# A change to a kernel

A Trainium2 kernel in raw Bass. Each change is traced through the code before it is run; then its result is given, and at the end why.

## The inputs

From the reference program:

~~~python
D_MODEL = 1024
BATCH = 1
SEQ = 512
DEPTH = 1
N_MIXERS = 4
N_SSD_LAYERS = (DEPTH + N_MIXERS - 1) // N_MIXERS
N_GLA_LAYERS = (DEPTH + N_MIXERS - 2) // N_MIXERS
N_RWKV_LAYERS = (DEPTH + N_MIXERS - 3) // N_MIXERS
N_S5_LAYERS = (DEPTH + N_MIXERS - 4) // N_MIXERS
DEEPNORM_ALPHA = (2 * DEPTH) ** 0.25
DEEPNORM_BETA = (8 * DEPTH) ** -0.25
LN_EPS = 1e-5
RMS_EPS = 1e-5
SSD_D_INNER = 2 * D_MODEL
SSD_HEAD_DIM = 64
SSD_N_HEADS = SSD_D_INNER // SSD_HEAD_DIM
SSD_N_GROUPS = 4
SSD_D_STATE = 128
SSD_CONV = 4
SSD_CHUNK = 64
SSD_CONV_DIM = SSD_D_INNER + 2 * SSD_N_GROUPS * SSD_D_STATE
SSD_IN_DIM = SSD_D_INNER + SSD_CONV_DIM + SSD_N_HEADS
GLA_N_HEADS = 4
GLA_D_K = D_MODEL // 2
GLA_D_V = D_MODEL
GLA_GATE_RANK = 16
GLA_TAU = 16.0
GLA_CHUNK = 64
GLA_IN_DIM = 2 * GLA_D_K + 2 * GLA_D_V + GLA_GATE_RANK
RWKV_HEAD_DIM = 64
RWKV_N_HEADS = D_MODEL // RWKV_HEAD_DIM
RWKV_DECAY_LORA = 64
RWKV_A_LORA = 64
RWKV_GATE_LORA = 160
RWKV_GN_EPS = 64e-5
TOP_K = 2
~~~

The reference program's inputs, by name, type and shape:

~~~text
x: float32 [1, 512, 1024]
c: float32 [1, 1024]
ada_w: float32 [1, 1024, 6144]
ada_b: float32 [1, 6144]
ln1_g: float32 [1, 1024]
ln1_b: float32 [1, 1024]
ln2_g: float32 [1, 1024]
ln2_b: float32 [1, 1024]
ssd_w_in: float32 [1, 1024, 5152]
ssd_conv_w: float32 [1, 4, 3072]
ssd_conv_b: float32 [1, 3072]
ssd_dt_bias: float32 [1, 32]
ssd_a_log: float32 [1, 32]
ssd_d: float32 [1, 32]
ssd_norm_g: float32 [1, 2048]
ssd_w_out: float32 [1, 2048, 1024]
gla_w_in: float32 [0, 1024, 3088]
gla_w_gate: float32 [0, 16, 512]
gla_b_gate: float32 [0, 512]
gla_norm_g: float32 [0, 1024]
gla_w_out: float32 [0, 1024, 1024]
rwkv_mu: float32 [0, 6, 1024]
rwkv_w_in: float32 [0, 3, 1024, 1024]
rwkv_w0: float32 [0, 1024]
rwkv_w_w1: float32 [0, 1024, 64]
rwkv_w_w2: float32 [0, 64, 1024]
rwkv_a0: float32 [0, 1024]
rwkv_w_a1: float32 [0, 1024, 64]
rwkv_w_a2: float32 [0, 64, 1024]
rwkv_w_g1: float32 [0, 1024, 160]
rwkv_w_g2: float32 [0, 160, 1024]
rwkv_k_k: float32 [0, 1024]
rwkv_k_a: float32 [0, 1024]
rwkv_r_k: float32 [0, 16, 64]
rwkv_gn_g: float32 [0, 1024]
rwkv_gn_b: float32 [0, 1024]
rwkv_w_out: float32 [0, 1024, 1024]
s5_w_in: float32 [0, 1024, 1024]
s5_a_re: float32 [0, 64, 64]
s5_a_im: float32 [0, 64, 64]
s5_log_dt: float32 [0, 64]
s5_b_re: float32 [0, 64, 64, 16]
s5_b_im: float32 [0, 64, 64, 16]
s5_c_re: float32 [0, 64, 16, 64]
s5_c_im: float32 [0, 64, 16, 64]
s5_d: float32 [0, 1024]
s5_w_glu: float32 [0, 1024, 2048]
s5_w_out: float32 [0, 1024, 1024]
moe_w_up: float32 [1, 16, 1024, 2048]
moe_w_down: float32 [1, 16, 1024, 1024]
router_w: float32 [1024, 16]
router_b: float32 [16]
~~~

## The kernel

This version passes the check below. Parts that the changes do not touch are left out, as marked.

~~~python
from contextlib import ExitStack
import numpy as np
import concourse.bass as bass
from concourse import mybir
F32 = mybir.dt.float32
F32R = mybir.dt.float32r
I32 = mybir.dt.int32
ALU = mybir.AluOpType
ACT = mybir.ActivationFunctionType
AX = mybir.AxisListType
ds = bass.ds
P = 128
D = 1024
T = 512
DC = D // P
# ... lines 16 to 21 left out
GW = DI // G
NTAP = 4
XBC = 2
NT = XBC + GW // P
ZT = GW // P
COL_X, COL_B, COL_C, COL_DT = DI, 2 * DI, 2 * DI + G * NS, 2 * DI + 2 * G * NS
E = 16
# ... lines 29 to 33 left out
CONSTS = 16
# ... lines 35 to 37 left out
ROWS = 2 * T
BLOCKS = ROUNDS * E
def build(nc, x, c, ada_w, ada_b, ln1_g, ln1_b, ln2_g, ln2_b, w_in, conv_w, conv_b, dt_bias, a_log,
          d_skip, norm_g, w_out, w_up, w_down, router_w, router_b, out):
    ctx = ExitStack()
    with ctx:
# ... lines 44 to 60 left out
        before = place(P)
# ... lines 62 to 65 left out
        modc = place(2 * DC)
# ... lines 67 to 75 left out
        earlier, later = (place(16).rearrange("p (e j) -> p e j", e=4) for _ in range(2))
        epsc = place(1)
        dtb = place(1)
        aneg = place(1)
        tok = place(TT * 96).rearrange("p (c s h) -> p c s h", c=TT, s=3)
        elast = place(HG * G * TT).rearrange("p (j n) -> p j n", j=HG)
        oacc = place(TT * D).rearrange("p (t n) -> p t n", t=TT)
# ... lines 83 to 89 left out
        both = place
        nblk_i = ctx.enter_context(nc.sbuf_tensor("nblk_i", [1, 2], I32))
        h2d = nc.dram_tensor("h2d", (T, D), F32).ap()
        ydram = nc.dram_tensor("ydram", (ROWS, D), F32).ap()
# ... lines 94 to 103 left out
        place = space(half, "ssd_r", 2 * DC * T + 4 * D + 2 * 4 * T + G * T + HG, F32R)
        hin = place(2 * DC * T).rearrange("p (s k t) -> p s k t", s=2, k=DC)
        wsplit = place(4 * D).rearrange("p (u s n) -> p u s n", u=2, s=2)
        ysplit = place(2 * 4 * T).rearrange("p (s k t) -> p s k t", s=2, k=4)
        acg = place(G * T).rearrange("p (g t) -> p g t", g=G)
# ... lines 109 to 114 stand in the diff
        bT = place(T)
        cT = place(T)
        conv = place(2 * T).rearrange("p (s t) -> p s t", s=2)
        yT = place(4 * T).rearrange("p (k t) -> p k t", k=4)
        btok = place(TT * NS).rearrange("p (c n) -> p c n", c=TT)
# ... lines 120 to 136 left out
        gtaps = place(5 * NT).rearrange("p (k j) -> p k j", k=5)
# ... lines 138 to 140 left out
        hraw = ada.rearrange("p s (h t) -> p (s h) t", h=2)
# ... lines 142 to 149 left out
        wlate = [hin[:, 0, 0:4, :].rearrange("p k t -> p (k t)").rearrange("p (s n) -> p s n", s=2),
                 acg.rearrange("p g t -> p (g t)").rearrange("p (s n) -> p s n", s=2)]
        wlast = [wsplit[:, 0], wsplit[:, 1], wlate[0], wlate[1]]
# ... lines 153 to 156 left out
        dtsplit = [ysplit[:, part, 0, 0:DC * 32].rearrange("p (k n) -> p k n", k=DC) for part in range(2)]
        rows = place(2 * P, m_at + 256).rearrange("p (s n) -> p s n", s=2)
        dtv = [place(T, m_at + 512 * (i + 1)) for i in range(5)]
# ... lines 160 to 177 left out
        first = [lnr[:, 0, :], lnr[:, 1, :], ring[4][:, 0:D], ring[5][:, 0:D]]
# ... lines 179 to 211 left out
        ps = ctx.enter_context(nc.psum_tensor("ps", [P, 8, 512], F32))
        bank = lambda i: ps[:, i, :]
# ... lines 214 to 216 left out
        ld_c, ld_small, ld_x, ld_wdt, ld_bg, ld_ln, ld_r, ld_out = sems("ld_c ld_small ld_x ld_wdt ld_bg ld_ln ld_r ld_out")
        s_const, s_cact, s_adaA, s_modp, s_rowp, s_rowc = sems("s_const s_cact s_adaA s_modp s_rowp s_rowc")
        s_xtp, s_hraw, s_hinh, s_hinl, s_hinv = sems("s_xtp s_hraw s_hinh s_hinl s_hinv")
        s_dth, s_dtl, s_dtp, s_dtv, s_pre, s_prea = sems("s_dth s_dtl s_dtp s_dtv s_pre s_prea")
        s_tokp, s_tok, s_el = sems("s_tokp s_tok s_el")
        s_uh, s_ul, s_unit = sems("s_uh s_ul s_unit")
        s_cv0, s_tap, s_cv, s_silu, s_gtap, s_zc, s_zs = sems("s_cv0 s_tap s_cv s_silu s_gtap s_zc s_zs")
# ... lines 224 to 231 left out
        ld_zero, s_first, s_h2f, s_x1p, s_pool = sems("ld_zero s_first s_h2f s_x1p s_pool")
# ... lines 233 to 243 left out
        x_bank = lambda k: 1 + k % 6
# ... lines 245 to 248 left out
        x_tile_bank = lambda g, i: (0, 1, 2, 6, 7, 1)[i] if isinstance(g, int) and g == 0 else i % 2
# ... lines 250 to 254 left out
        ctx.enter_context(nc.allow_non_contiguous_dma("columns of a few constants"))
        block = ctx.enter_context(nc.Block())
        def groups(run, body, last):
            with run.Fori(0, G - 1) as g:
# ... lines 259 to 264 stand in the diff
            return TU * g + (XU + i)
        def unit_x(g, i):
            return i if isinstance(g, int) and g == 0 else TU * g + (i - TU + XU + ZU)
        def unit_o(g, q, last):
            return TU * g + (XU + ZU + (0 if last else XU) + q)
        def moe_unit(b, i, first=False):
            return AHEAD + i if first else MU * b + (AHEAD + i - 4)
        part_slot = lambda i: (i + 2) % PARTS
        def moe_loads(b, i):
            return 16 * (MU // RING) * b + 16 * (i // RING)
        @block.sync
        def _(sp):
# ... lines 277 to 283 stand in the diff
                    sp.dma_start(adaA[k], adaA_v[:, k, 0:2 * D]).then_inc(ld_adaA[k], 16)
                else:
                    for n in range(2):
                        sp.dma_start(column_half(adaA[k], n), column_half(adaA_v[:, k, 0:2 * D], n)).then_inc((ld_adaA[k], ld_ada[1])[n], 16)
            w_v = w_in.rearrange("l (k p) n -> p (l k) n", p=P)
            def load_tile(u, slot, col):
                sp.wait_ge(s_ul, u - 1)
                sp.dma_start(stage[:, slot, :].rearrange("p (k n) -> p k n", k=DC), w_v[:, :, ds(col, P)]).then_inc(ld_u[slot], 16)
# ... lines 292 to 294 left out
            for i in range(NT):
                sp.dma_start(x_stage[i].rearrange("p (k n) -> p k n", k=DC), w_v[:, :, x_col(0, i):x_col(0, i) + P]).then_inc(x_ld[i], 16)
# ... lines 297 to 303 left out
            def mod_piece(k):
                if k == 2:
                    sp.wait_ge(s_silu, NT * G)
                elif k == 3:
                    sp.wait_ge(s_y, 4 * G)
                elif k == 4:
                    sp.wait_ge(s_ms, G)
                sp.dma_start(pieces[k], adaA_v[:, k, ds((G - 1) * D + 2 * D, D)]).then_inc(ld_adaA[k], 16)
            def last_turn():
                g = G - 1
                load_z = lambda i: load_tile(unit_z(g, i), i % 2, g * GW + i * P)
                def load_o(q):
                    sp.wait_ge(s_ul, unit_o(g, q, True) - 1)
# ... lines 317 to 404 left out
            final = sp.value_load(nblk_i[0:1, 1:2], min_val=E - 1, max_val=BLOCKS - 1)
# ... lines 406 to 427 left out
            sp.wait_ge(s_xgt, 2 * final + 2)
            sp.wait_ge(s_first, 1)
            for t in range(TT):
                if t == 1:
                    sp.wait_ge(s_hp, 2 * final + 4)
                elif t == 2:
                    sp.wait_ge(s_wl, moe_unit(final, MU))
                sp.dma_start(first[t], ydram[t * P:(t + 1) * P, :]).then_inc(ld_y[t], 16)
                sp.dma_start(second[t], ydram[T + t * P:T + (t + 1) * P, :]).then_inc(ld_y[t], 16)
                if t == 2:
                    sp.wait_ge(s_wl, moe_unit(final, MU + 1))
                    for i, row in enumerate((ln2_g, ln2_b)):
                        sp.dma_start(lnr2[:, i, :], row[0:1, :].broadcast_to([P, D])).then_inc(ld_ln, 16)
            for t in range(TT - 1):
                sp.wait_ge(s_sum, 2 * TT + t + 1)
                sp.dma_start(out[0, t * P:(t + 1) * P, :], first[t]).then_inc(ld_out, 16)
            for n in range(2):
                sp.wait_ge(s_done, n + 1)
                sp.dma_start(out[0, (TT - 1) * P:, n * 512:(n + 1) * 512], first[TT - 1][:, n * 512:(n + 1) * 512]).then_inc(ld_out, 16)
            sp.wait_ge(ld_out, 16 * (TT + 1))
        @block.gpsimd
        def _(pool):
            pool.memset(ones, 1.0).then_inc(s_const, 1)
            pool.memset(epsc, EPS).then_inc(s_const, 1)
            pool.memset(onep, 1.0).then_inc(s_const, 1)
            pool.iota(iota, pattern=[[1, P]], base=0, channel_multiplier=0, allow_small_or_imprecise_dtypes=True).then_inc(s_const, 1)
            pool.iota(tokc, pattern=[[P, TT]], base=-ROWS, channel_multiplier=1, allow_small_or_imprecise_dtypes=True).then_inc(s_const, 1)
            pool.wait_ge(s_const, 5)
            pool.memset(onep[:, 1:2], 0.0).then_inc(s_const, 1)
            sel_of = lambda out, op, base, pattern, cm: pool.affine_select(out=out, in_=ones[:, 0:out.free_size()], compare_op=op, fill=0.0, base=base, pattern=pattern, channel_multiplier=cm)
            sel_of(causal, ALU.is_ge, 0, [[1, P]], -1).then_inc(s_const, 1)
            sel_of(before, ALU.is_ge, -1, [[1, P]], -1).then_inc(s_const, 1)
            sel_of(ident, ALU.is_equal, 0, [[1, P]], -1).then_inc(s_const, 1)
            sel_of(gmask, ALU.is_ge, 0, [[-HG, G]], 1).then_inc(s_const, 1)
            sel_of(earlier, ALU.is_ge, -1, [[1, 4], [-1, 4]], 0).then_inc(s_const, 1)
            sel_of(later, ALU.is_ge, -1, [[-1, 4], [1, 4]], 0).then_inc(s_const, 1)
            pool.wait_ge(s_const, 10)
            pool.affine_select(out=gmask, in_=gmask, compare_op=ALU.is_ge, fill=0.0, base=HG - 1,
                               pattern=[[HG, G]], channel_multiplier=-1).then_inc(s_const, 1)
            pool.memset(halves[0:2, :], 1.0).then_inc(s_const, 1)
            pool.wait_ge(s_const, 14)
            pool.affine_select(out=halves[0:2, :], in_=halves[0:2, :], compare_op=ALU.is_ge, fill=0.0, base=0,
                               pattern=[[1, P]], channel_multiplier=-HD).then_inc(s_const, 1)
            pool.wait_ge(s_const, 15)
            pool.affine_select(out=halves[0:2, :], in_=halves[0:2, :], compare_op=ALU.is_ge, fill=0.0, base=HD - 1,
                               pattern=[[-1, P]], channel_multiplier=HD).then_inc(s_const, 1)
            def unit_low(u, slot, to=None):
                to = wsplit[:, slot] if to is None else to
                pool.wait_ge(s_uh, u + 1)
# ... lines 477 to 495 stand in the diff
                    pool.wait_ge(s_y, 4 * g + (h - 4) // 2 + 1)
                pool.tensor_tensor(ch[:, h % 4, :], cT[:, P:], ebc[:, h % 2, P:], ALU.mult).then_inc(s_ch, 1)
            def turn(g, last):
                heads_after = {1: (0, 1), 2: (2,), 3: (3,), 4: (4, 5), 5: (6, 7)}
                for i in range(TU - (XU if last else 0)):
                    unit_low(TU * g + (XU + i), i % 2, wlate[i - 6] if last and i >= 6 else None)
# ... lines 502 to 539 left out
            pool.wait_ge(ld_zero, 32)
# ... lines 541 to 548 left out
            final = pool.value_load(nblk_i[0:1, 1:2], min_val=E - 1, max_val=BLOCKS - 1)
# ... lines 550 to 560 left out
            pool.wait_ge(s_idxp, final + 2)
            pool.tensor_copy(tokl, idx[:, ds(final - 1, 2), 0]).then_inc(s_pool, 1)
# ... lines 563 to 567 left out
            pool.wait_ge(s_sel, final + 3)
# ... lines 569 to 572 left out
            pool.wait_ge(ld_sc, 16 * final)
            pool.sem_inc(s_first, 1)
            pool.wait_ge(s_wl, moe_unit(final + 1, 0) + 1)
            pool.sem_inc(s_ready, 1)
            for t in range(TT):
                pool.wait_ge(ld_y[t], 48)
                pool.tensor_tensor(x1[:, t, :], x1[:, t, :], first[t], ALU.add).then_inc(s_sum, 1)
                pool.wait_ge(s_sum, 2 * t + 1)
                pool.tensor_tensor(x1[:, t, :], x1[:, t, :], second[t], ALU.add).then_inc(s_sum, 1)
            for t in range(TT - 1):
                pool.wait_ge(s_nrm, TT + t + 1)
                pool.tensor_tensor(first[t], first[t], lnr2[:, 1, :], ALU.add).then_inc(s_sum, 1)
        @block.scalar
        def _(act):
            act.sem_inc(s_e, 1)
            act.dma_start(rows[0:96, 0, :], conv_w.rearrange("a k (j p) -> (a k j) p", p=P)).then_inc(ld_small, 16)
            act.dma_start(rows[96:120, 0, :], conv_b.rearrange("a (j p) -> (a j) p", p=P)).then_inc(ld_small, 16)
            act.dma_start(rows[0:16, 1, :], norm_g.rearrange("a (j p) -> (a j) p", p=P)).then_inc(ld_small, 16)
            act.dma_start(rows[16:24, 1, :], ln1_g.rearrange("a (j p) -> (a j) p", p=P)).then_inc(ld_small, 16)
            act.dma_start(rows[24:32, 1, :], ln1_b.rearrange("a (j p) -> (a j) p", p=P)).then_inc(ld_small, 16)
            act.dma_start(rows[32:48, 1, :], ada_b[:, 0:2 * D].rearrange("a (j p) -> (a j) p", p=P)).then_inc(ld_small, 16)
            act.dma_start(dsrow[0:2, :], d_skip.rearrange("a (j two) -> two (a j)", two=2)).then_inc(ld_small, 16)
            act.dma_start(dtb[0:32, :], dt_bias.rearrange("a h -> h a")).then_inc(ld_small, 16)
            act.dma_start(aneg[0:32, :], a_log.rearrange("a h -> h a")).then_inc(ld_small, 16)
            act.dma_start(wdt, w_in.rearrange("l (k p) n -> p (l k) n", p=P)[:, :, COL_DT:COL_DT + 32]).then_inc(ld_wdt, 16)
            act.wait_ge(ld_c, 16)
            act.activation(cact, ccol, ACT.Silu).then_inc(s_cact, 1)
            def unit_high(u, slot, nth):
                act.wait_ge(ld_u[slot], 16 * nth)
                act.wait_ge(s_unit, u - 1)
# ... lines 603 to 627 stand in the diff
                act.wait_ge(s_unit, unit_x(g, i) + 1)
                if i == 0:
                    act.wait_ge(s_gtap, 3 * g + 3)
                if i >= 2 or not (isinstance(g, int) and g == 0):
                    act.wait_ge(s_silu, NT * g + i - 1)
                act.activation(conv[:, i % 2, :], bank(x_tile_bank(g, i)), ACT.Identity, bias=gtaps[:, 4, i:i + 1],
                               scale=gtaps[:, 3, i:i + 1]).then_inc(s_cv0, 1)
            def silu(g, i):
                act.wait_ge(s_cv, NT * g + i + 1)
                to = bT if i == 0 else cT if i == 1 else xT[:, i - XBC, :]
                act.activation(to, conv[:, i % 2, :], ACT.Silu).then_inc(s_silu, 1)
            def zcopy(g, i):
                act.wait_ge(s_unit, unit_z(g, i) + 1)
                act.activation(yT[:, i, :], bank(i % 2), ACT.Identity).then_inc(s_zc, 1)
            def exps(g, h):
                act.wait_ge(s_seg, HG * g + h + 1)
                act.activation(seg[:, h % 2], seg[:, h % 2], ACT.Exp).then_inc(s_dec, 1)
                if h >= 2:
                    act.wait_ge(s_ch, HG * g + h - 1)
                act.activation(ebc[:, h % 2, :], bank(2 + h % 2), ACT.Exp).then_inc(s_e, 1)
# ... lines 648 to 652 left out
            def y_high(g, q):
                act.activation(ysplit[:, 0, q, :], yT[:, q, :], ACT.Identity, scale=gnd[:, 0, q:q + 1]).then_inc(s_yh, 1)
            def turn(g, last):
                turn_unit(g, 1)
                act.wait_ge(s_btr, g + 1)
                act.activation(btok, bank4(5), ACT.Identity).then_inc(s_btok, 1)
# ... lines 659 to 678 left out
                if not last:
                    conv0(g + 1, 0)
# ... lines 681 to 683 left out
                if not last:
                    silu(g + 1, 0)
                    conv0(g + 1, 1)
# ... lines 687 to 697 left out
                if not last:
                    conv0(g + 1, 2)
# ... lines 700 to 702 left out
                if not last:
                    conv0(g + 1, 3)
                    turn_unit(g, 9)
                if last:
                    act.wait_ge(s_abc, HG * G)
                    for i in (6, 7):
                        act.wait_ge(ld_u[i % 2], 16 * (TU // 2 * g + (2 + i // 2)))
                        act.activation(wlate[i - 6][:, 0, :], stage[:, i % 2, :], ACT.Identity).then_inc(s_uh, 1)
                else:
                    for i in (4, 5):
                        silu(g + 1, i - 2)
                        conv0(g + 1, i)
                        turn_unit(g, i + 6)
                    silu(g + 1, 4)
                    silu(g + 1, 5)
# ... lines 718 to 745 stand in the diff
            silu(0, 3)
# ... lines 747 to 752 stand in the diff
            def half_rows(h):
                act.wait_ge(s_h2t, h + 1)
                if h >= 4:
                    act.wait_ge(s_lg, h - 3)
                act.activation(preT[h % 4], bank4(turn_bank(h)), ACT.Identity).then_inc(s_h2tc, 1)
            def deviation(t):
                act.wait_ge(s_var1, t + 1)
                act.activation(rstd[:, t:t + 1], mv[:, t, 1:2], ACT.Sqrt, bias=epsc).then_inc(s_sd1, 1)
            def fold_diagonals():
# ... lines 762 to 764 left out
                for a, col in enumerate((rowa, rowb)):
                    for k in range(DC):
                        op = act.activation(diag[a][:, k, :], ident, ACT.Identity, scale=col[:, k:k + 1])
                    op.then_inc(s_diag, 1)
            def fold_copy(i):
                act.wait_ge(s_rws, 2 + i)
                n = i % 2
                act.activation(modr[:, 2 - i // 2, n * 512:(n + 1) * 512], bank(fold_bank[i]), ACT.Identity).then_inc(s_fold, 1)
            def normalise(t):
                act.wait_ge(s_shift, t + 1)
                act.wait_ge(s_h2t, TT + t + 1)
                act.activation(xt[:, t, :], xt[:, t, :], ACT.Identity, bias=shift[:, t:t + 1], scale=rstd[:, t:t + 1]).then_inc(s_nrm, 1)
            def high(b, i):
                act.wait_ge(ld_w[i % RING], moe_loads(b, i))
                if isinstance(b, int) and b == 1 and i < DC:
# ... lines 780 to 782 left out
                act.activation(wr[:, part_slot(i), 0, :], ring[i % RING], ACT.Identity).then_inc(s_wh, 1)
# ... lines 784 to 851 left out
            act.activation(lnr, lnr, ACT.Identity, scale=ALPHA).then_inc(s_fold, 1)
            moe_first()
            act.wait_ge(s_nblk, 1)
            final = act.value_load(nblk_i[0:1, 1:2], min_val=E - 1, max_val=BLOCKS - 1)
# ... lines 856 to 860 left out
            act.wait_ge(s_ye, final + 1)
            act.wait_ge(s_wu, moe_unit(final + 1, 1))
            act.activation(rows2[:, 0, :], yblk, ACT.Identity).then_inc(s_lasth, 1)
            for t in range(TT):
                act.wait_ge(s_var1, TT + t + 1)
                act.activation(rstd[:, t:t + 1], mv[:, t, 1:2], ACT.Sqrt, bias=epsc).then_inc(s_sd1, 1)
                if t < TT - 1:
                    act.wait_ge(s_shift, TT + t + 1)
                    act.activation(first[t], first[t], ACT.Identity, scale=rstd[:, t:t + 1]).then_inc(s_nrm, 1)
        @block.vector
        def _(dve):
            for s in (s_oacc, s_var, s_stu, s_adau, s_yl, s_bcu, s_ye):
                dve.sem_inc(s, 1)
            def xbc_taps(g):
                dve.tensor_copy(gtaps[:, :, 0:1], taps[:, :, ds(g + 16, 1)]).then_inc(s_gtap, 1)
                dve.tensor_copy(gtaps[:, :, 1:2], taps[:, :, ds(g + 20, 1)]).then_inc(s_gtap, 1)
                dve.tensor_copy(gtaps[:, :, 2:NT], taps[:, :, ds(4 * g, 4)]).then_inc(s_gtap, 1)
                dve.wait_ge(s_gtap, 3 * g + 3)
            dve.memset(acg.bitcast(F32), 0.0).then_inc(s_rowc, 1)
            dve.wait_ge(s_const, CONSTS)
            dve.tensor_copy(gmask[32:64, :], gmask[0:32, :]).then_inc(s_rowc, 1)
            dve.tensor_reduce(every8, ident.rearrange("p (a j) -> p j a", j=HG), AX.X, ALU.add).then_inc(s_rowc, 1)
            dve.wait_ge(s_rowc, 3)
            dve.tensor_copy(every8r, every8).then_inc(s_rowc, 1)
            dve.wait_ge(s_cact, 1)
            for k in range(DC - 1):
# ... lines 887 to 892 left out
                if k == DC - 3:
# ... lines 894 to 896 left out
                    dve.tensor_copy(taps, ps[:, 0, 0:120].rearrange("p (k j) -> p k j", k=5)).then_inc(s_rowc, 1)
                    dve.tensor_copy(normg32, ps[:, 0, 128:160]).then_inc(s_rowc, 1)
                    dve.tensor_copy(dskip, ps[:, 0, 192:208]).then_inc(s_rowc, 1)
                    dve.tensor_copy(own[:, 0], pairs4(ps[:, 0, 160:168])).then_inc(s_rowc, 1)
# ... lines 901 to 915 stand in the diff
                p = k // 2
                if k % 2 == 0:
                    dve.wait_ge(s_modp, p + 1)
                    dve.tensor_tensor(modc[:, 4 * p:4 * p + 4], ps[:, mod_bank(p), 224 + 4 * p:228 + 4 * p], modb[:, 4 * p:4 * p + 4], ALU.add).then_inc(s_rowc, 1)
# ... lines 920 to 931 stand in the diff
                    s = NTAP - 1 - k
                    if n:
                        dve.wait_ge(s_tap, 2 * (NT * g + i) + n)
                    op = dve.scalar_tensor_tensor(conv[:, i % 2, s:], ps[:, x_tile_bank(g, i), 0:T - s], gtaps[:, k, i:i + 1],
                                                  conv[:, i % 2, s:], ALU.mult, ALU.add)
                    op.then_inc(s_cv if n == 2 else s_tap, 1)
            def seg_head(g, h):
# ... lines 939 to 941 left out
                for k in range(TT):
                    a = gtok[:, k, 0, h:h + 1]
                    op = dve.tensor_scalar(seg[:, h % 2, k, :], ps[:, 2 + h % 2, k * P:(k + 1) * P], a, a, ALU.min, ALU.subtract)
# ... lines 945 to 959 left out
            def state_step(g, k):
                dve.wait_ge(s_st, 3 * g + k + 1)
                if k == 0:
                    dve.tensor_copy(state[:, 0, :], bank(5)).then_inc(s_stu, 1)
                else:
# ... lines 965 to 968 left out
                    dve.tensor_tensor(state[:, k, :], stmp, bank(5), ALU.add).then_inc(s_stu, 1)
# ... lines 970 to 974 left out
            def gate_row(g, n, b):
# ... lines 976 to 979 left out
                dve.scalar_tensor_tensor(row, bank(b), onep[:, ds(g, 1)], row, ALU.add, ALU.add).then_inc(s_bcu, 1)
# ... lines 981 to 994 left out
            def residual(n, t):
                cols = slice(n * 512, (n + 1) * 512)
                i = n * TT + t
                o, to = oacc[:, t, cols], xt[:, t, cols]
# ... lines 999 to 1021 left out
            def turn(g, last):
# ... lines 1023 to 1067 left out
                if not last:
                    xbc_tile(g + 1, 3)
# ... lines 1070 to 1073 left out
                if not last:
                    xbc_tile(g + 1, 4)
                    ada_piece(g, 2)
                    ada_piece(g, 3)
                    xbc_tile(g + 1, 5)
# ... lines 1079 to 1089 left out
                for n in range(0 if last else 2):
                    for t in range(TT):
                        if t < TT - 1:
                            dve.wait_ge(s_out, 6 * g + 3 * n + t + 1)
                        else:
                            dve.wait_ge(s_unit, unit_o(g, 2 * n + 1, last) + 1)
                        if n == 0 and t == 0:
                            dve.wait_ge(ld_zero, 32)
                        o = oacc[:, t, n * 512:(n + 1) * 512]
                        dve.scalar_tensor_tensor(o, bank(out_bank(t)), rstd4[:, t:t + 1], o, ALU.mult, ALU.add).then_inc(s_oacc, 1)
                        if n and t in (1, 2):
                            gate_row(g, t - 1, t - 1)
# ... lines 1102 to 1108 stand in the diff
                pre[0] += 1
# ... lines 1110 to 1119 stand in the diff
            step(dve.tensor_tensor(cv, cv, lv, ALU.add))
            step(dve.scalar_tensor_tensor(v, v, 0.0, cv, ALU.max, ALU.add))
            dve.wait_ge(s_dtv, 1)
            dve.tensor_scalar(cv, v, aneg[0:32, :], None, ALU.mult).then_inc(s_dtv, 1)
            dve.wait_ge(s_dtv, 2)
# ... lines 1125 to 1130 left out
            step(dve.tensor_tensor(ev.rearrange("p (c t) -> p c t", t=P), acum3[:, :, P - 1:P].broadcast_to([32, TT, P]), acum3, ALU.subtract))
            dve.wait_ge(s_prea, 6)
            dve.tensor_tensor(ysplit[32:64, 0, 1, :], stk[0:32], ysplit[0:32, 0, 1, :].bitcast(F32), ALU.subtract).then_inc(s_dtv, 2)
            xbc_tile(0, 1)
            dve.wait_ge(s_prea, 7)
            step(dve.tensor_tensor(stk[64:96], ev, v, ALU.mult))
            xbc_tile(0, 2)
            xbc_tile(0, 3)
            xbc_tile(0, 4)
# ... lines 1140 to 1142 left out
            xbc_tile(0, 5)
            dve.wait_ge(s_tok, 2)
            groups(dve, lambda g: turn(g, False), lambda g: turn(g, True))
            def scale(t):
# ... lines 1147 to 1154 left out
            def low(b, i):
                dve.wait_ge(s_wh, moe_unit(b, i) + 1)
                dve.tensor_tensor(wr[:, part_slot(i), 1, :], ring[i % RING], wr[:, part_slot(i), 0, :].bitcast(F32), ALU.subtract).then_inc(s_wl, 1)
# ... lines 1158 to 1314 left out
            final = dve.value_load(nblk_i[0:1, 1:2], min_val=E - 1, max_val=BLOCKS - 1)
# ... lines 1316 to 1333 left out
            def finish(t):
                dve.wait_ge(s_var1, TT + t + 1)
                dve.wait_ge(s_sum, 2 * t + 2)
                link(dve.scalar_tensor_tensor(two(first[t]), ps[:, row_bank[t]:row_bank[t] + 2, :], mv[:, t, 0:1], two(lnr2[:, 0, :]), ALU.subtract, ALU.mult))
                dve.wait_ge(s_sd1, TT + t + 1)
                dve.reciprocal(rstd[:, t:t + 1], rstd[:, t:t + 1]).then_inc(s_shift, 1)
                if t == TT - 1:
                    dve.wait_ge(s_shift, 2 * TT)
                    for n in range(2):
                        cols = slice(n * 512, (n + 1) * 512)
                        dve.scalar_tensor_tensor(first[t][:, cols], first[t][:, cols], rstd[:, t:t + 1], lnr2[:, 1, cols], ALU.mult, ALU.add).then_inc(s_done, 1)
# ... lines 1345 to 1351 left out
        def _(pe):
            mm = nc.tensor.matmul
            pe.wait_ge(s_const, CONSTS)
            def x_chunk(k):
                for t in range(TT):
                    op = nc.tensor.transpose(ps[:, x_bank(k), t * P:(t + 1) * P], oacc[:, t, k * P:(k + 1) * P], ident)
                op.then_inc(s_xtp, 1)
            pe.wait_ge(ld_small, 16 * 9)
            nc.tensor.transpose(ps[:, 0, 0:120], rows[0:120, 0, :], ident[0:120, 0:120]).then_inc(s_rowp, 1)
            nc.tensor.transpose(ps[:, 0, 128:176], rows[0:48, 1, :], ident[0:48, 0:48]).then_inc(s_rowp, 1)
            mm(ps[:, 0, 192:208], halves[0:2, :], dsrow[0:2, :], start=True, stop=True).then_inc(s_rowp, 1)
# ... lines 1363 to 1365 left out
            pe.wait_ge(s_rowc, 9)
            for p in range(4):
                if p == 0:
                    pe.wait_ge(s_adaA, DC)
                elif p >= 2:
                    pe.wait_ge(s_adaA, DC + 1)
                    pe.wait_ge(s_rowc, 9 + p - 1)
# ... lines 1373 to 1378 stand in the diff
                        col, j = 224 + 2 * a + k + 2 * p, a * DC + k
                        op = mm(ps[:, mod_bank(p), col:col + 1], accA[:, j * P:(j + 1) * P], ones[:, 0:1], start=True, stop=True)
                op.then_inc(s_modp, 1)
            def parts(slot, k, n):
# ... lines 1383 to 1399 stand in the diff
                tile(unit_x(g, i), i % 2, bank(x_tile_bank(g, i)))
            def z_tile(g, i):
                if i >= 2:
                    pe.wait_ge(s_zc, ZT * g + i - 1)
                elif i == 0:
                    pe.wait_ge(s_xw, 3 * g + 1)
                else:
# ... lines 1407 to 1421 stand in the diff
            for j in range(HG):
                op = mm(ps[:, 4, j * 16:(j + 1) * 16], every8r[:, j:j + 1].broadcast_to([P, P]), acl[:, :, P - 1], start=True, stop=True)
            op.then_inc(s_tokp, 1)
            pe.wait_ge(s_pre, 10)
# ... lines 1426 to 1432 stand in the diff
                mm(bank(2 + h % 2), every8r[:, h:h + 1].broadcast_to([P, P]),
                   acg[:, ds(g, 1), :].rearrange("p a t -> p (a t)"), start=True, stop=True).then_inc(s_abc, 1)
            def state_sum(g, k):
                pe.wait_ge(s_xw, 3 * g + k + 1)
                if k == 0:
# ... lines 1438 to 1440 left out
                mm(bank(5), btok[:, k, :], xw[:, k, :], start=True, stop=True).then_inc(s_st, 1)
            def y_pair(g, q):
# ... lines 1443 to 1449 left out
                for k in range(TT):
                    for hh in range(2):
                        h = 2 * q + hh
                        o = ps[hh * HD:(hh + 1) * HD, 6 + q % 2, k * P:(k + 1) * P]
                        op = mm(o, xdt[:, k, h * HD:(h + 1) * HD], mh[:, h % 4, k, :], start=True, stop=(k == 0))
                        if k:
                            op = mm(o, state[:, k - 1, h * HD:(h + 1) * HD], ch[:, h % 4, (k - 1) * P:k * P], start=False, stop=True)
                op.then_inc(s_y, 1)
            def mod_piece(k):
                pe.wait_ge(ld_adaA[k], 16 * 2)
                for n in range(2):
                    op = mm(bank(2 + n), cact[:, k:k + 1].broadcast_to([P, P]), pieces[k][:, n * 512:(n + 1) * 512], start=(k == 0), stop=(k == DC - 1))
# ... lines 1462 to 1465 left out
            def project(n, t):
# ... lines 1467 to 1473 left out
                for kk in range(2):
                    if t == 0:
                        pe.wait_ge(s_ul, unit_o(G - 1, 2 * n + kk, True) + 1)
                    part = wlast[2 * n + kk]
                    for k2 in range(2):
# ... lines 1479 to 1481 left out
                        wh, wl = (part[:, s, k2 * 512:(k2 + 1) * 512] for s in range(2))
# ... lines 1483 to 1563 left out
            def turn(g, last):
# ... lines 1565 to 1621 left out
                for q in range(0 if last else OU):
# ... lines 1623 to 1626 left out
                    wh, wl = parts(q % 2, 2, 512)
# ... lines 1628 to 1678 left out
            def down(u, j, first_bank, rows):
                slot = part_slot(j)
# ... lines 1681 to 1782 left out
            final = pe.value_load(nblk_i[0:1, 1:2], min_val=E - 1, max_val=BLOCKS - 1)
# ... lines 1784 to 1830 left out
~~~

## The check

Each version is built for the chip and then run in the instruction-level simulator with its race detector on. The run must end, and the outputs must be finite and agree with the reference within bounds. A version can fail by a data race, a semaphore race, a deadlock, NaN or inf, wrong values, a read of memory that it has not written, or a refusal by the build. The simulator fills memory that was never written with NaN and refuses most reads of bytes that still belong to an earlier tile.

## Change 1, to the kernel above

~~~diff
--- before.py
+++ after.py
@@ -109,6 +109,9 @@
         every8r = place(HG)
         place = space(half, "ssd", 23724, F32)
         stage = place(2 * D).rearrange("p (u n) -> p u n", u=2)
+        def open_part(i, s):
+            return ysplit[:, s, 2:4, :].rearrange("p k t -> p (k t)") if i % 3 == 2 else wsplit[:, i % 3, s, :]
+        modcol = lambda k, a: modc[:, 4 * (k // 2) + 2 * a + k % 2:4 * (k // 2) + 2 * a + k % 2 + 1]
         x_stage = [stage[:, 0, :], stage[:, 1, :]] + [modr[:, i, :] for i in range(4)]
         adaA_at = place.top[0]
         xT = place(4 * T).rearrange("p (k t) -> p k t", k=4)
@@ -259,6 +262,7 @@
                 body(g)
             last(G - 1)
         ZU, XU, OU = ZT, NT, 4
+        POOL_LOWS = 6
         TU = ZU + XU + OU
         assert XU % 2 == 0 and TU % 2 == 0 and ZU % 2 == 0
         def unit_z(g, i):
@@ -277,7 +281,7 @@
             sp.dma_start(ccol, c.rearrange("a (p k) -> p (a k)", k=DC)).then_inc(ld_c, 16)
             adaA_v = ada_w.rearrange("l (p k) n -> p (l k) n", k=DC)
             for k in range(DC):
-                if k == DC - 2:
+                if k == DC - 1:
                     for t in range(TT):
                         sp.dma_start(oacc[:, t, :], x[0, t * P:(t + 1) * P, :]).then_inc(ld_x, 16)
                 if k < DC - 1:
@@ -477,19 +481,18 @@
                 pool.tensor_tensor(to[:, 1, :], stage[:, slot, :], to[:, 0, :].bitcast(F32), ALU.subtract).then_inc(s_ul, 1)
             def open_low(i):
                 pool.wait_ge(s_uh, i + 1)
-                pool.tensor_tensor(wsplit[:, i % 2, 1, :], x_stage[i], wsplit[:, i % 2, 0, :].bitcast(F32), ALU.subtract).then_inc(s_ul, 1)
+                pool.tensor_tensor(open_part(i, 1), x_stage[i], open_part(i, 0).bitcast(F32), ALU.subtract).then_inc(s_ul, 1)
             pool.wait_ge(s_dth, 1)
             pool.tensor_tensor(dtsplit[1], wdt, dtsplit[0].bitcast(F32), ALU.subtract).then_inc(s_dtl, 1)
-            for k in range(0, DC, 2):
+            open_low(0)
+            for k in range(POOL_LOWS):
+                pool.wait_ge(s_hraw, k + 1)
                 pool.wait_ge(s_hinh, k + 1)
                 pool.tensor_tensor(hin[:, 1, k, :], hraw[:, k % 4, :], hin[:, 0, k, :].bitcast(F32), ALU.subtract).then_inc(s_hinl, 1)
-                if k == 4:
-                    open_low(0)
-            open_low(1)
+            for i in range(1, XU):
+                open_low(i)
             pool.wait_ge(s_xtp, DC)
             pool.memset(oacc, 0.0).then_inc(s_const, 1)
-            for i in range(2, XU):
-                open_low(i)
             def decayed_c(g, h):
                 pool.wait_ge(s_e, HG * g + h + 2)
                 if h >= 4:
@@ -603,25 +606,19 @@
                 act.activation(wsplit[:, slot, 0, :], stage[:, slot, :], ACT.Identity).then_inc(s_uh, 1)
             def open_high(i):
                 act.wait_ge(x_ld[i], 16)
-                if i >= 2:
-                    act.wait_ge(s_unit, i - 1)
-                act.activation(wsplit[:, i % 2, 0, :], x_stage[i], ACT.Identity).then_inc(s_uh, 1)
+                if i >= 3:
+                    act.wait_ge(s_unit, i - 2)
+                act.activation(open_part(i, 0), x_stage[i], ACT.Identity).then_inc(s_uh, 1)
             act.wait_ge(ld_wdt, 16)
             act.activation(dtsplit[0], wdt, ACT.Identity).then_inc(s_dth, 1)
-            act.wait_ge(ld_small, 16 * 9)
-            act.activation(aneg[0:32, :], aneg[0:32, :], ACT.Exp).then_inc(s_prea, 1)
+            open_high(0)
             for k in range(DC):
-                act.wait_ge(s_hraw, k + 1)
-                act.activation(hin[:, 0, k, :], hraw[:, k % 4, :], ACT.Identity).then_inc(s_hinh, 1)
-                if k == 4:
-                    open_high(0)
+                if k % 2 == 0:
+                    act.wait_ge(s_rowc, 9 + k // 2 + 1)
+                act.wait_ge(s_xtp, k + 1)
+                act.activation(hin[:, 0, k, :], bank(x_bank(k)), ACT.Identity, bias=modcol(k, 0), scale=modcol(k, 1)).then_inc(s_hinh, 1)
             open_high(1)
-            act.wait_ge(s_dtp, 1)
-            act.activation(dtv[0][0:32], ps[0:32, 3, :], ACT.Identity, bias=dtb[0:32]).then_inc(s_prea, 1)
-            act.wait_ge(s_pre, 1)
-            act.activation(dtv[1][0:32], dtv[1][0:32], ACT.Exp, scale=-1.0).then_inc(s_prea, 1)
-            act.wait_ge(s_pre, 2)
-            act.activation(dtv[4][0:32], dtv[2][0:32], ACT.Ln).then_inc(s_prea, 1)
+            open_high(2)
             def turn_unit(g, i):
                 unit_high(TU * g + (XU + i), i % 2, TU // 2 * g + (2 + i // 2))
             def conv0(g, i):
@@ -718,28 +715,33 @@
                     turn_unit(g, 12)
                     turn_unit(g, 13)
                     turn_unit(g + 1, 0)
+            act.wait_ge(s_dtp, 1)
+            act.activation(dtv[0][0:32], ps[0:32, 3, :], ACT.Identity, bias=dtb[0:32]).then_inc(s_prea, 1)
+            conv0(0, 0)
+            act.wait_ge(s_pre, 1)
+            act.activation(dtv[1][0:32], dtv[1][0:32], ACT.Exp, scale=-1.0).then_inc(s_prea, 1)
+            act.wait_ge(ld_small, 16 * 9)
+            act.activation(aneg[0:32, :], aneg[0:32, :], ACT.Exp).then_inc(s_prea, 1)
+            open_high(3)
+            act.wait_ge(s_pre, 2)
+            act.activation(dtv[4][0:32], dtv[2][0:32], ACT.Ln).then_inc(s_prea, 1)
             act.wait_ge(s_prea, 4)
             act.wait_ge(s_pre, 3)
             act.activation(dtv[2][0:32], dtv[4][0:32], ACT.Exp, scale=-1.0).then_inc(s_prea, 1)
-            for i in range(2):
-                conv0(0, i)
-                open_high(i + 2)
-            act.wait_ge(s_const, CONSTS + 1)
-            for a in range(2):
-                act.dma_start(ydram.rearrange("(a t p) n -> p a t n", a=2, p=P)[:, a], oacc).then_inc(ld_zero, 16)
+            conv0(0, 1)
+            open_high(4)
             act.wait_ge(s_pre, 8)
             act.activation(ysplit[0:32, 0, 1, :], stk[0:32], ACT.Identity).then_inc(s_prea, 1)
             act.wait_ge(s_pre, 9)
             act.activation(dtv[1][0:32], dtv[1][0:32], ACT.Exp).then_inc(s_prea, 1)
+            open_high(5)
             silu(0, 0)
+            conv0(0, 2)
             silu(0, 1)
-            conv0(0, 2)
-            open_high(4)
+            conv0(0, 3)
             act.wait_ge(s_dtv, 4)
             for g in range(G):
                 act.activation(acg[0:64, g, :], ysplit[0:64, 0, 1, :].bitcast(F32), ACT.Identity, scale=gmask[0:64, g:g + 1]).then_inc(s_prea, 1)
-            conv0(0, 3)
-            open_high(5)
             silu(0, 2)
             conv0(0, 4)
             turn_unit(0, 0)
@@ -747,6 +749,9 @@
             conv0(0, 5)
             silu(0, 4)
             silu(0, 5)
+            act.wait_ge(s_const, CONSTS + 1)
+            for a in range(2):
+                act.dma_start(ydram.rearrange("(a t p) n -> p a t n", a=2, p=P)[:, a], oacc).then_inc(ld_zero, 16)
             act.wait_ge(s_tok, 2)
             act.activation(elast, elast, ACT.Exp).then_inc(s_el, 1)
             groups(act, lambda g: turn(g, False), lambda g: turn(g, True))
@@ -901,15 +906,13 @@
                     dve.tensor_scalar(own[:, 1], pairs4(ps[:, 0, 168:176]), 1.0, None, ALU.add).then_inc(s_rowc, 1)
                     dve.wait_ge(s_rowc, 9)
                     xbc_taps(0)
-                    dve.wait_ge(s_prea, 1)
-                    dve.tensor_scalar(aneg[0:32, :], aneg[0:32, :], -1.0, None, ALU.mult).then_inc(s_dtv, 1)
             dve.wait_ge(s_adaA, DC - 1)
             for n in range(2):
                 dve.wait_ge((ld_adaA[DC - 1], ld_ada[1])[n], 16)
                 half = column_half(accA, n)
                 dve.scalar_tensor_tensor(half, column_half(adaA[DC - 1], n), cact[:, DC - 1:DC], half, ALU.mult, ALU.add).then_inc(s_adaA, 1)
-            modcol = lambda k, a: modc[:, 4 * (k // 2) + 2 * a + k % 2:4 * (k // 2) + 2 * a + k % 2 + 1]
             def hin_low(k):
+                dve.wait_ge(s_hraw, k + 1)
                 dve.wait_ge(s_hinh, k + 1)
                 dve.tensor_tensor(hin[:, 1, k, :], hraw[:, k % 4, :], hin[:, 0, k, :].bitcast(F32), ALU.subtract).then_inc(s_hinv, 1)
             for k in range(DC):
@@ -920,12 +923,11 @@
                     dve.wait_ge(s_rowc, 9 + p + 1)
                 dve.wait_ge(s_xtp, k + 1)
                 if k >= 4:
-                    dve.wait_ge(s_hinv if k % 2 else s_hinl, k // 2 - 1)
+                    dve.wait_ge(s_hinl, k - 3)
                 dve.tensor_scalar(hraw[:, k % 4, :], bank(x_bank(k)), modcol(k, 1), modcol(k, 0),
                                   ALU.mult, ALU.add).then_inc(s_hraw, 1)
-                if k >= 2 and k % 2 == 0:
-                    hin_low(k - 1)
-            hin_low(DC - 1)
+            for k in range(POOL_LOWS, DC):
+                hin_low(k)
             def xbc_tile(g, i):
                 dve.wait_ge(s_cv0, NT * g + i + 1)
                 for n, k in enumerate((2, 1, 0)):
@@ -1102,7 +1104,7 @@
                     if n == 0:
                         ada_piece(g, 6)
                         ada_piece(g, 7)
-            dve.wait_ge(s_prea, 2)
+            dve.wait_ge(s_prea, 1)
             v, ev, uv, cv, lv = (a[0:32] for a in dtv)
             pre = [0]
             def step(op):
@@ -1110,10 +1112,12 @@
                 op.then_inc(s_pre, 1)
                 dve.wait_ge(s_pre, pre[0])
             step(dve.scalar_tensor_tensor(ev, v, -1.0, v, ALU.mult, ALU.max))
-            dve.wait_ge(s_prea, 3)
+            dve.wait_ge(s_prea, 2)
             step(dve.tensor_scalar(uv, ev, 1.0, None, ALU.add))
             step(dve.tensor_scalar(cv, uv, -1.0, None, ALU.add))
             step(dve.tensor_tensor(cv, ev, cv, ALU.subtract))
+            dve.wait_ge(s_prea, 3)
+            dve.tensor_scalar(aneg[0:32, :], aneg[0:32, :], -1.0, None, ALU.mult).then_inc(s_dtv, 1)
             xbc_tile(0, 0)
             dve.wait_ge(s_prea, 5)
             step(dve.tensor_tensor(cv, cv, uv, ALU.mult))
@@ -1373,6 +1377,7 @@
                 if p == 3:
                     for k in (6, 7):
                         pe.wait_ge(s_hraw, k - 5)
+                        pe.wait_ge(s_hinh, k - 5)
                         x_chunk(k)
                 for a in range(2):
                     for k in (2 * p, 2 * p + 1):
@@ -1383,17 +1388,21 @@
                 return wsplit[:, slot, 0, :].rearrange("p (k n) -> p k n", k=k), wsplit[:, slot, 1, :].rearrange("p (k n) -> p k n", k=k)
             def tile(u, slot, to):
                 pe.wait_ge(s_ul, u + 1)
-                wh, wl = parts(slot, DC, P)
+                products_of(parts(slot, DC, P), to)
+            def open_tile(i):
+                if i == NT - 1:
+                    pe.wait_ge(s_cv, 2)
+                pe.wait_ge(s_ul, i + 1)
+                products_of([open_part(i, s).rearrange("p (k n) -> p k n", k=DC) for s in range(2)], bank(x_tile_bank(0, i)))
+            def products_of(w, to):
+                wh, wl = w
                 for k in range(DC):
                     mm(to, wh[:, k, :], hin[:, 0, k, :], start=(k == 0), stop=False)
                     mm(to, wh[:, k, :], hin[:, 1, k, :], start=False, stop=False)
                     op = mm(to, wl[:, k, :], hin[:, 0, k, :], start=False, stop=(k == DC - 1))
                 op.then_inc(s_unit, 1)
             def xbc_tile(g, i):
-                if isinstance(g, int) and g == 0:
-                    if i == NT - 1:
-                        pe.wait_ge(s_cv, 2)
-                elif i >= 2:
+                if i >= 2:
                     pe.wait_ge(s_cv, NT * g + i - 1)
                 else:
                     pe.wait_ge(s_zc, ZT * (g - 1) + i + 3)
@@ -1407,15 +1416,29 @@
                     pe.wait_ge(s_xdt, TT * g + 4)
                 tile(unit_z(g, i), i % 2, bank(i % 2))
             pe.wait_ge(s_dtl, 1)
+            pe.wait_ge(s_ul, 1)
             pe.wait_ge(s_hraw, 3)
+            pe.wait_ge(s_hinh, 3)
+            pe.wait_ge(s_rowc, 9 + 3)
+            dt, to = ps[0:32, 3, :], bank(x_tile_bank(0, 0))
+            wh, wl = (open_part(0, s).rearrange("p (k n) -> p k n", k=DC) for s in range(2))
             for k in range(DC):
-                pe.wait_ge(s_hinv if k % 2 else s_hinl, k // 2 + 1)
-                mm(ps[0:32, 3, :], dtsplit[0][:, k, :], hin[:, 0, k, :], start=(k == 0), stop=False)
-                mm(ps[0:32, 3, :], dtsplit[0][:, k, :], hin[:, 1, k, :], start=False, stop=False)
-                op = mm(ps[0:32, 3, :], dtsplit[1][:, k, :], hin[:, 0, k, :], start=False, stop=(k == DC - 1))
-            op.then_inc(s_dtp, 1)
-            for i in range(NT - 1):
-                xbc_tile(0, i)
+                if k < POOL_LOWS:
+                    pe.wait_ge(s_hinl, k + 1)
+                else:
+                    pe.wait_ge(s_hinv, k - POOL_LOWS + 1)
+                first, final = k == 0, k == DC - 1
+                mm(dt, dtsplit[0][:, k, :], hin[:, 0, k, :], start=first, stop=False)
+                mm(to, wh[:, k, :], hin[:, 0, k, :], start=first, stop=False)
+                mm(dt, dtsplit[0][:, k, :], hin[:, 1, k, :], start=False, stop=False)
+                mm(to, wh[:, k, :], hin[:, 1, k, :], start=False, stop=False)
+                dt_op = mm(dt, dtsplit[1][:, k, :], hin[:, 0, k, :], start=False, stop=final)
+                if final:
+                    dt_op.then_inc(s_dtp, 1)
+                op = mm(to, wl[:, k, :], hin[:, 0, k, :], start=False, stop=final)
+            op.then_inc(s_unit, 1)
+            for i in range(1, NT - 1):
+                open_tile(i)
             pe.wait_ge(s_prea, 7 + G)
             pe.wait_ge(s_rowc, 4)
             acl = acg.rearrange("p g (c t) -> p (g c) t", t=P)
@@ -1426,7 +1449,7 @@
             for k in range(TT):
                 op = nc.tensor.transpose(ps[:, 5, k * 96:(k + 1) * 96], stk[0:96, k * P:(k + 1) * P], ident[0:96, 0:96])
             op.then_inc(s_tokp, 1)
-            xbc_tile(0, NT - 1)
+            open_tile(NT - 1)
             def acum_rows(g, h):
                 if h >= 2:
                     pe.wait_ge(s_e, HG * g + h - 1 + 1)
~~~

### Trace

1. Hunks in order.
   - Names: `open_part(i, s)` maps i%3 = 0, 1 to `wsplit[:, 0/1, s]` and 2 to `ysplit[:, s, 2:4]`. `modcol` moves to the outer scope. `POOL_LOWS = 6`.
   - Sync: the `x` loads go out before ada piece 7 instead of piece 6.
   - Pool: `open_low(0)` first, hin lows k = 0..5, then `open_low(1..5)`, then the `oacc` memset.
   - Scalar: `open_high` waits `s_unit, i - 2`; hin highs are read from PSUM banks 1..6; `aneg`, the dt chain, convs and zero DMAs are reordered.
   - Vector: hin lows 6 and 7 only, `s_hinl, k - 3`, renumbered `s_prea`, later `aneg` negation.
   - Tensor: extra `s_hinh` wait before chunks 6 and 7, dt products interleaved with unit 0, then `open_tile`.

2. Sizes. GW/P = 4, so NT = XU = 6 and TU = 14. `ysplit[:, s, 2:4, :]` is 2×512 = 1024 columns, as in a `wsplit` part. `dtsplit` uses `ysplit[:, part, 0, 0:256]` and the cumulative rows use `ysplit[0:64, 0, 1, :]`, so k = 2, 3 are disjoint from both. `ysplit` and `wsplit` are F32R places and the low's operand is bitcast to F32. Nothing new is allocated.

3. Are `modc` columns ready for the scalar engine? `s_rowc`: memset, gmask, every8, every8r give 4; taps, normg32, dskip, own, own give 9; the modc adds give 10..13. The scalar waits are 10 at k=0, 11 at k=2, 12 at k=4, 13 at k=6. Each is the value after the add of its pair. Bias is column 0 and scale is column 1, matching DVE's `modcol(k, 1)` mult and `modcol(k, 0)` add.

4. Do high and low still match? High is ACT's scale·x+bias rounded to F32R; low is DVE's `hraw` minus that high. A last-bit difference between engines is absorbed in low. Pool and DVE both wait `s_hraw, k + 1` and `s_hinh, k + 1`.

5. `hraw` slots, k%4. DVE at k=4 waits `s_hinl` 1, k=5 waits 2, k=6 waits 3, k=7 waits 4, which are Pool's reads of k=0..3 in the same slots. Lows 4 and 5 sit in slots 0 and 1, which are not rewritten. DVE does lows 6 and 7 itself from slots 2 and 3. The final `s_hinl` is 6 and `s_hinv` 2. PE waits `s_hinl` 1..6, then `s_hinv` 1 and 2: reachable. Whether an omitted sync line waits an old count cannot be seen.

6. Banks of the x chunks: k=0..5 in banks 1..6, k=6, 7 in 1, 2. Chunk 6 waits `s_hraw` 1 and `s_hinh` 1, chunk 7 waits 2 and 2, so both readers have finished. Circularity? High 0 needs `s_rowc` 10, `s_xtp` 1 and `open_high(0)`, whose load is independent. PE reaches p=3 after p=0..2, so no cycle forms.

7. Can ACT and DVE read one bank at once? Both wait `s_xtp, k + 1` and the modc value, and nothing orders `act.activation(... bank(x_bank(k)) ...)` against `dve.tensor_scalar(hraw..., bank(x_bank(k)) ...)`. Neither writes, so no value depends on the order in memory. The Trainium skill's PSUM page, however, states that two engines in one bank × quadrant collide on the chip, reads against reads included. Whether the simulator's detector counts two reads is not shown. This remains the open risk; as a plain data race it needs a write, and there is none.

8. Writes into those banks. dt goes to bank 3, last used by k=2: `s_hraw` 3 and `s_hinh` 3. Unit 0 goes to bank 0 after `s_rowc` 12, the read of modc pair 2. The p ≥ 2 wait (`9 + p - 1`) suggests two alternating banks; `mod_bank` itself is omitted. Unit 1 (bank 1), 2 (bank 2), 3 (6) and 4 (7) follow `s_hinv` 2, which needs all 8 highs and raws. Unit 5 (bank 1) waits `s_cv` 2. The interleaved groups lie in banks 3 and 0, so neither start clears the other's bits.

9. Open weight slots. `open_high(3)` waits `s_unit` 1 (unit 0 done), 4 waits 2, 5 waits 3: each the previous user of its part. Each PE unit waited for `s_ul`, so Pool's read is done too. `turn_unit(0,0)` is unit 6 in `wsplit` slot 0, waiting `s_unit` 5; unit 3 used that slot. Unit 7 waits 6; unit 4 used slot 1. Stage reloads wait `s_ul` 5 or more, beyond units 0 and 1.

10. Removed ordering: `dtb` is now read before ACT's `ld_small` wait. ACT waited `s_dtp` 1, and PE had passed `pe.wait_ge(ld_small, 16 * 9)`, which closes it. `aneg` itself has its own wait before Exp.

11. `s_prea`: dtv0 1, exp 2, aneg 3, Ln 4, exp 5, row copy 6, exp 7, acg 8..11. DVE waits 1, 2, 3, 5, 6, 7 at the matching uses, PE waits 7 + G = 11. `s_pre` 3 before Exp over `dtv[2]` covers DVE's read of `uv`. `s_dtv` 1 is reached after the fourth step, before `dve.wait_ge(s_dtv, 1)`.

12. Deadlock walk. ACT `conv0(0,0)` needs unit 0, which PE finishes after highs 0..7. Pool low 1 then feeds unit 1, `conv0(0,1)`. DVE tile 0 needs `s_cv0` 1, given before `s_pre` 1 is waited. `open_high(5)` needs unit 2, fed by high 2. `conv0(0,2)` follows silu 0, `conv0(0,3)` follows silu 1 and unit 3. DVE tile 1 sits after `s_prea` 6, and ACT reaches 7 without needing it. `acg` needs `s_dtv` 4, posted before DVE tile 1. `conv0(0,5)` needs unit 5, after `s_prea` 11 and `s_pre` 10, both already passed by ACT. All progress.

13. Zeroing: Pool memsets `oacc` after `s_xtp` 8 and after open low 5; ACT's DMAs wait `s_const` 17; DVE's first update waits `ld_zero` 32. No cycle.

14. Names: PE's `first, final` become locals hiding the outer tile list `first`; no printed PE line uses that list. `products_of` is defined before any call runs.

15. Weighing: counts, slots and banks close on the printed lines. The riskiest new access is the unordered pair of reads of `bank(x_bank(k))`; chunk reuse is closed by `pe.wait_ge(s_hinh, k - 5)`, but the read pair itself is closed only by neither being a write. The forecast is a pass, with a bank-conflict report as the main alternative.

Verdict before the run: it passes the check (chance of passing: 69 in 100).

### Result

The version failed with a data race.

~~~text
PsumBankConflict: PSUM bank conflict (core 0): DVE READ(ps) and the earlier Activation READ(ps) both use PSUM bank 1, partitions 0-31, and nothing orders them: the earlier instruction is Activation instruction #14 and engine DVE is only synchronized with Activation instructions through #11.
Prior Instruction I-1032 : ACT Activation wait:S[s_xtp]>=1 out=[dt.float32r@ssd_r_set:[[18440, 128], [1, 512]]] in=[dt.float32@ps_set+512:[[4096, 128], [1, 512]], dt.float32@both_set+792:[[10194, 128], [1, 1]], dt.float32@both_set+794:[[10194, 128], [1, 1]], 0] func=ActivationFunctionType.Identity  update:S[s_hinh]++1
Current Instruction I-1893 : DVE TensorScalarPtr wait:S[s_xtp]>=1 out=[dt.float32@ssd_set+21674:[[23724, 128], [1, 512]]] in=[dt.float32@ps_set+512:[[4096, 128], [1, 512]], dt.float32@both_set+794:[[10194, 128], [1, 1]], dt.float32@both_set+792:[[10194, 128], [1, 1]]] op0=AluOpType.mult reverse0=False op1=AluOpType.add reverse1=False apply_transpose=False is_tensor_scalar_addr=False is_scalar_tensor_tensor=False is_tensor_tensor_scan=False negate_second_output=False  update:S[s_hraw]++1
~~~

## Trying a fix

Step 7 found it: Activation #14 is the `s_hinh` read of bank 1, I-1893 the `s_hraw` read, and both wait only `s_xtp` 1; DVE knows Activation through #11. A repair must order every pair; an ACT wait on `s_hraw` leaves DVE free of a new wait.

~~~diff
--- before.py
+++ after.py
@@ -617,4 +617,5 @@
                     act.wait_ge(s_rowc, 9 + k // 2 + 1)
                 act.wait_ge(s_xtp, k + 1)
+                act.wait_ge(s_hraw, k + 1)
                 act.activation(hin[:, 0, k, :], bank(x_bank(k)), ACT.Identity, bias=modcol(k, 0), scale=modcol(k, 1)).then_inc(s_hinh, 1)
             open_high(1)
~~~

DVE's read of chunk k now ends before ACT's read starts, for all eight chunks. Reuse of banks 1 and 2 stays closed by PE's waits on both counts. No cycle: DVE k = 4 needs `s_hinl` 1, which needs only high 0, raw 0 and the opening weight part. No count or space changes. The main risk is a second fault hidden behind this early one, likely in the reordered opening or in left-out lines. Chance of passing: 84 in 100.

The patched version passed the check.

The run confirms that the added wait orders the two readers of each x chunk's bank and that nothing else fails the check; the patched version was not run on a chip. The patch cures the fault, keeps the high part read from PSUM and gives up the overlap of the two reads. The forecast's "which needs only high 0, raw 0 and the opening weight part" omits Pool's earlier wait `pool.wait_ge(s_dth, 1)`, which causes no cycle. The forecast's "both wait only `s_xtp` 1" holds for the two instructions as the message prints them; in the code both engines also wait for `s_rowc` 10 first, which does not order the two reads against each other. The patch puts back the wait on `s_hraw` that the change had taken from the scalar engine's loop.

## Why change 1 failed

The rule that decides the case comes from the Trainium skill's PSUM page: two engines may not use one bank and quadrant at once, reads against reads included. Before the change the scalar engine read `hraw[:, k % 4, :]` in SBUF after `act.wait_ge(s_hraw, k + 1)`, so only the vector engine read the x chunks from these banks. A chip would be at risk too (not run): the page reports a collision error with status 1004 and mostly wrong data for colliding readers.

The trace in hindsight. Step 7 found the pair and the page's rule but discounted both with "as a plain data race it needs a write". The bank rule on that page needs no write. The two equal waits, `s_xtp, k + 1`, with no other wait that orders either engine behind the other's read of that chunk, showed before the run that nothing separates the reads. Step 15 repeated the error by calling the pair "closed only by neither being a write".

Step 6 is right about the reuse of banks 1 and 2 by chunks 6 and 7, but it orders both readers against the tensor engine, not against each other. The patched version still relies on those waits.

Step 12 also misstates one thing: the scalar engine does not wait for `s_pre` 10 on its way to `conv0(0, 5)`. The tensor engine does, and the vector engine posts it after `s_prea` 7. The conclusion of progress there does not depend on this.

To carry over. When a change makes a second engine access a PSUM bank and quadrant that another engine also accesses, check that semaphores order the two accesses against each other, directly or through other engines. Two reads of one bank and quadrant that are released by the same producer's increment, with nothing else to order them, can collide even though neither writes.
